# Semaphore hand-off of the Winograd operand sums from the Vector engine to the Tensor engine in the output projection

A Trainium2 kernel in raw Bass, reviewed for correctness before it was run.

## The reference

~~~python
import math
import jax
import jax.numpy as jnp
from jax import lax
import numpy as np
D_MODEL = 1024
BATCH = 1
SEQ = 1024
DEPTH = 1
DEC_BATCH = 8
DEC_SEQ = 4
PAST_LEN = 8192
PAGE_SIZE = 128
S5_WIDTH = D_MODEL // 4
S5_GROUP = 16
S5_GROUPS = S5_WIDTH // S5_GROUP
S5_STATE = 64
S5_DT_MIN = 1e-3
S5_DT_MAX = 1e-1
RW_WIDTH = D_MODEL // 2
RW_HEAD = 64
RW_HEADS = RW_WIDTH // RW_HEAD
RW_DECAY_LORA = 32
RW_AAA_LORA = 32
RW_GATE_LORA = 64
RW_COLS = 3 * RW_WIDTH + RW_DECAY_LORA + RW_AAA_LORA + RW_GATE_LORA
RW_SPLITS = (RW_WIDTH, 2 * RW_WIDTH, 3 * RW_WIDTH, 3 * RW_WIDTH + RW_DECAY_LORA,
             3 * RW_WIDTH + RW_DECAY_LORA + RW_AAA_LORA)
RW_GN_EPS = 1e-5 * RW_HEAD
HG_WIDTH = D_MODEL // 4
HG_HEAD = 64
HG_HEADS = HG_WIDTH // HG_HEAD
HG_CHUNK = 16
HG_GATE_FLOOR = 1e-30
N_BRANCH = 3
IN_COLS = S5_WIDTH + RW_COLS + 4 * HG_WIDTH + N_BRANCH * D_MODEL
IN_SPLITS = (S5_WIDTH, S5_WIDTH + RW_COLS, S5_WIDTH + RW_COLS + HG_WIDTH,
             S5_WIDTH + RW_COLS + 2 * HG_WIDTH, S5_WIDTH + RW_COLS + 3 * HG_WIDTH,
             S5_WIDTH + RW_COLS + 4 * HG_WIDTH)
D_FF = 256 * ((8 * D_MODEL // 3 + 255) // 256)
CONV_W = 3
RMS_EPS = 1e-6
F32 = jnp.float32
kernel_name = 'hybrid_s5_rwkv7_hgrn2_convffn_step'
def rms_norm(x, g):
    xf = x.astype(F32)
    return xf * lax.rsqrt(jnp.mean(xf * xf, axis=-1, keepdims=True) + RMS_EPS) * g.astype(F32)
def modulate(x, g, shift, scale):
    return rms_norm(x, g) * (1.0 + scale[:, None, :]) + shift[:, None, :]
def _complex_affine_combine(e1, e2):
    a1r, a1i, b1r, b1i = e1
    a2r, a2i, b2r, b2i = e2
    return (a2r * a1r - a2i * a1i, a2r * a1i + a2i * a1r,
            a2r * b1r - a2i * b1i + b2r, a2r * b1i + a2i * b1r + b2i)
def s5_mixer(u, s_prev, lam_re, lam_im, log_dt, b_re, b_im, c_re, c_im, d_skip, w_glu, b_glu):
    n, l, _ = u.shape
    ug = u.astype(F32).reshape(n, l, S5_GROUPS, S5_GROUP)
    lr = lam_re.astype(F32)
    li = lam_im.astype(F32)
    dt = jnp.exp(log_dt.astype(F32))[:, None]
    mag = jnp.exp(lr * dt)
    ar = mag * jnp.cos(li * dt)
    ai = mag * jnp.sin(li * dt)
    den = lr * lr + li * li
    zr = ((ar - 1.0) * lr + ai * li) / den
    zi = (ai * lr - (ar - 1.0) * li) / den
    bbr = zr[..., None] * b_re - zi[..., None] * b_im
    bbi = zr[..., None] * b_im + zi[..., None] * b_re
    er = jnp.einsum('nlgc,gpc->nlgp', ug, bbr)
    ei = jnp.einsum('nlgc,gpc->nlgp', ug, bbi)
    pr = s_prev[..., 0].astype(F32)
    pi = s_prev[..., 1].astype(F32)
    er = er.at[:, 0].add(ar * pr - ai * pi)
    ei = ei.at[:, 0].add(ar * pi + ai * pr)
    ar_t = jnp.broadcast_to(ar, er.shape)
    ai_t = jnp.broadcast_to(ai, ei.shape)
    _, _, sr, si = lax.associative_scan(_complex_affine_combine, (ar_t, ai_t, er, ei), axis=1)
    y = jnp.einsum('nlgp,gcp->nlgc', sr, c_re) - jnp.einsum('nlgp,gcp->nlgc', si, c_im)
    y = y.reshape(n, l, S5_WIDTH) + d_skip * u
    y = jax.nn.gelu(y)
    y = y * jax.nn.sigmoid(y @ w_glu + b_glu)
    return y, jnp.stack([sr[:, -1], si[:, -1]], axis=-1)
def rwkv7_mixer(p, shift_prev, s_prev, mu, w0, w2, a0, a2, g2, k_k, k_a, r_k, ln_w, ln_b):
    n, l, _ = p.shape
    p = p.astype(F32)
    p_prev = jnp.concatenate([shift_prev[:, None, :].astype(F32), p[:, :-1]], axis=1)
    xm = p + (p_prev - p) * mu
    r, k, v, wd, ad, gd = jnp.split(xm, RW_SPLITS, axis=-1)
    w = -jax.nn.softplus(-(w0 + jnp.tanh(wd) @ w2)) - 0.5
    decay = jnp.exp(-jnp.exp(w))
    a = jax.nn.sigmoid(a0 + ad @ a2)
    g = jax.nn.sigmoid(gd) @ g2
    def hd(t):
        return t.reshape(n, l, RW_HEADS, RW_HEAD)
    kk = hd(k * k_k)
    kk = kk / jnp.maximum(jnp.sqrt(jnp.sum(kk * kk, axis=-1, keepdims=True)), 1e-12)
    k = hd(k * (1.0 + (a - 1.0) * k_a))
    r, v, decay, a = hd(r), hd(v), hd(decay), hd(a)
    seq = tuple(jnp.moveaxis(t, 1, 0) for t in (r, decay, k, v, -kk, kk * a))
    def step(s, inp):
        r_t, w_t, k_t, v_t, a_t, b_t = inp
        sa = jnp.einsum('nhvk,nhk->nhv', s, a_t)
        s = (s * w_t[:, :, None, :] + sa[..., None] * b_t[:, :, None, :]
             + v_t[..., None] * k_t[:, :, None, :])
        return s, jnp.einsum('nhvk,nhk->nhv', s, r_t)
    s_last, y = lax.scan(step, s_prev.astype(F32), seq)
    y = jnp.moveaxis(y, 0, 1)
    mean = jnp.mean(y, axis=-1, keepdims=True)
    var = jnp.mean(jnp.square(y - mean), axis=-1, keepdims=True)
    y = ((y - mean) * lax.rsqrt(var + RW_GN_EPS)).reshape(n, l, RW_WIDTH) * ln_w + ln_b
    bonus = jnp.sum(r * k * r_k, axis=-1, keepdims=True) * v
    y = (y + bonus.reshape(n, l, RW_WIDTH)) * g
    return y, p[:, -1], s_last
def hgrn2_mixer(q, f, i, og, s_prev, lower, norm_g):
    n, l, _ = q.shape
    lower = lower.astype(F32)
    sig_f = jax.nn.sigmoid(f.astype(F32))
    fgate = lower + (1.0 - lower) * sig_f
    log_f = jnp.log(jnp.maximum(fgate, HG_GATE_FLOOR))
    k = 1.0 - fgate
    q = jax.nn.silu(q.astype(F32))
    pad = (-l) % HG_CHUNK
    nc = (l + pad) // HG_CHUNK
    def to_blocks(t):
        t = t.reshape(n, l, HG_HEADS, HG_HEAD)
        t = jnp.pad(t, ((0, 0), (0, pad), (0, 0), (0, 0)))
        return t.reshape(n, nc, HG_CHUNK, HG_HEADS, HG_HEAD).transpose(1, 0, 3, 2, 4)
    causal = jnp.tril(jnp.ones((HG_CHUNK, HG_CHUNK), dtype=bool))[:, :, None]
    def step(s, blk):
        qc, kc, vc, gc = blk
        b = jnp.cumsum(gc, axis=2)
        o_inter = jnp.einsum('nhtk,nhkv->nhtv', qc * jnp.exp(b), s)
        diff = b[:, :, :, None, :] - b[:, :, None, :, :]
        dec = jnp.where(causal, jnp.exp(jnp.where(causal, diff, 0.0)), 0.0)
        att = jnp.einsum('nhtk,nhsk,nhtsk->nhts', qc, kc, dec)
        o_intra = jnp.einsum('nhts,nhsv->nhtv', att, vc)
        b_end = b[:, :, -1]
        s = (jnp.exp(b_end)[..., None] * s
             + jnp.einsum('nhsk,nhsv->nhkv', kc * jnp.exp(b_end[:, :, None, :] - b), vc))
        return s, o_inter + o_intra
    blocks = tuple(to_blocks(t) for t in (q, k, i.astype(F32), log_f))
    s_last, o = lax.scan(step, s_prev.astype(F32), blocks)
    o = o.transpose(1, 0, 3, 2, 4).reshape(n, nc * HG_CHUNK, HG_HEADS, HG_HEAD)[:, :l]
    o = o * lax.rsqrt(jnp.mean(o * o, axis=-1, keepdims=True) + RMS_EPS)
    o = o.reshape(n, l, HG_WIDTH) * norm_g * jax.nn.sigmoid(og)
    return o, s_last
def causal_dwconv(buf, w, b, l):
    out = b + w[0] * buf[:, 0:l]
    for j in range(1, CONV_W):
        out = out + w[j] * buf[:, j:j + l]
    return out
def run_trunk(x, c, st_s5, st_shift, st_rw, st_hg, st_conv, lower, final_g, prm):
    n, l, _ = x.shape
    cs = jax.nn.silu(c.astype(F32))
    h_res = x.astype(F32)
    out_s5, out_shift, out_rw, out_hg, out_conv = [], [], [], [], []
    for layer in range(DEPTH):
        p = {name: arr[layer] for name, arr in prm.items()}
        mod = cs @ p['w_ada'] + p['b_ada']
        sh1, sc1, gt1, sh2, sc2, gt2 = jnp.split(mod, 6, axis=-1)
        h = modulate(h_res, p['g_mix'], sh1, sc1)
        z = h @ p['w_in']
        u_a, p_b, q_c, f_c, i_c, og_c, gate_logits = jnp.split(z, IN_SPLITS, axis=-1)
        y_a, s5_new = s5_mixer(u_a, st_s5[layer], p['s5_lambda_re'], p['s5_lambda_im'],
                               p['s5_log_dt'], p['s5_b_re'], p['s5_b_im'], p['s5_c_re'],
                               p['s5_c_im'], p['s5_d'], p['s5_w_glu'], p['s5_b_glu'])
        y_b, shift_new, rw_new = rwkv7_mixer(p_b, st_shift[layer], st_rw[layer], p['rw_mu'],
                                             p['rw_w0'], p['rw_w2'], p['rw_a0'], p['rw_a2'],
                                             p['rw_g2'], p['rw_k_k'], p['rw_k_a'], p['rw_r_k'],
                                             p['rw_ln_w'], p['rw_ln_b'])
        y_c, hg_new = hgrn2_mixer(q_c, f_c, i_c, og_c, st_hg[layer], lower[layer], p['hg_norm'])
        gates = jax.nn.sigmoid(gate_logits).reshape(n, l, N_BRANCH, D_MODEL)
        merged = (gates[:, :, 0] * (y_a @ p['w_lift_a'])
                  + gates[:, :, 1] * (y_b @ p['w_lift_b'])
                  + gates[:, :, 2] * (y_c @ p['w_lift_c']))
        h_res = h_res + gt1[:, None, :] * (merged @ p['w_out'])
        h2 = modulate(h_res, p['g_ffn'], sh2, sc2)
        up = h2 @ p['w_up']
        buf = jnp.concatenate([st_conv[layer].astype(F32), up], axis=1)
        conv = causal_dwconv(buf, p['conv_w'], p['conv_b'], l)
        a_ff, b_ff = jnp.split(conv, 2, axis=-1)
        h_res = h_res + gt2[:, None, :] * ((jax.nn.gelu(a_ff) * b_ff) @ p['w_down'])
        out_s5.append(s5_new)
        out_shift.append(shift_new)
        out_rw.append(rw_new)
        out_hg.append(hg_new)
        out_conv.append(buf[:, -(CONV_W - 1):])
    y = rms_norm(h_res, final_g).astype(x.dtype)
    return y, (jnp.stack(out_s5), jnp.stack(out_shift), jnp.stack(out_rw),
               jnp.stack(out_hg), jnp.stack(out_conv))
def setup_inputs(seed: int = 0) -> dict:
    keys = iter(jax.random.split(jax.random.key(seed), 64))
    def nrm(shape, std):
        return std * jax.random.normal(next(keys), shape, F32)
    def unif(shape, lo, hi):
        return jax.random.uniform(next(keys), shape, F32, lo, hi)
    L = DEPTH
    d_in = D_MODEL ** -0.5
    n_idx = jnp.arange(S5_STATE, dtype=F32)
    return {
        'x_prompt': nrm((BATCH, SEQ, D_MODEL), 1.0),
        'x_sample': nrm((DEC_BATCH, DEC_SEQ, D_MODEL), 1.0),
        'c_prompt': nrm((BATCH, D_MODEL), 1.0),
        'c_sample': nrm((DEC_BATCH, D_MODEL), 1.0),
        'state_s5': nrm((L, DEC_BATCH, S5_GROUPS, S5_STATE, 2), 0.2),
        'state_rwkv_shift': nrm((L, DEC_BATCH, RW_COLS), 1.0),
        'state_rwkv': nrm((L, DEC_BATCH, RW_HEADS, RW_HEAD, RW_HEAD), 0.3),
        'state_hgrn': nrm((L, DEC_BATCH, HG_HEADS, HG_HEAD, HG_HEAD), 0.5),
        'state_ffn_conv': nrm((L, DEC_BATCH, CONV_W - 1, 2 * D_FF), 1.0),
        'w_ada': nrm((L, D_MODEL, 6 * D_MODEL), 0.5 * d_in),
        'b_ada': nrm((L, 6 * D_MODEL), 0.01),
        'g_mix': 1.0 + nrm((L, D_MODEL), 0.1),
        'g_ffn': 1.0 + nrm((L, D_MODEL), 0.1),
        'w_in': nrm((L, D_MODEL, IN_COLS), d_in),
        's5_lambda_re': -0.5 + nrm((L, S5_GROUPS, S5_STATE), 0.01),
        's5_lambda_im': math.pi * n_idx + nrm((L, S5_GROUPS, S5_STATE), 0.01),
        's5_log_dt': unif((L, S5_GROUPS), math.log(S5_DT_MIN), math.log(S5_DT_MAX)),
        's5_b_re': nrm((L, S5_GROUPS, S5_STATE, S5_GROUP), (2 * S5_GROUP) ** -0.5),
        's5_b_im': nrm((L, S5_GROUPS, S5_STATE, S5_GROUP), (2 * S5_GROUP) ** -0.5),
        's5_c_re': nrm((L, S5_GROUPS, S5_GROUP, S5_STATE), 0.5),
        's5_c_im': nrm((L, S5_GROUPS, S5_GROUP, S5_STATE), 0.5),
        's5_d': nrm((L, S5_WIDTH), 0.5),
        's5_w_glu': nrm((L, S5_WIDTH, S5_WIDTH), S5_WIDTH ** -0.5),
        's5_b_glu': nrm((L, S5_WIDTH), 0.01),
        'rw_mu': unif((L, RW_COLS), 0.0, 1.0),
        'rw_w0': unif((L, RW_WIDTH), -6.0, 1.0),
        'rw_w2': nrm((L, RW_DECAY_LORA, RW_WIDTH), 0.1),
        'rw_a0': nrm((L, RW_WIDTH), 0.5),
        'rw_a2': nrm((L, RW_AAA_LORA, RW_WIDTH), 0.1),
        'rw_g2': nrm((L, RW_GATE_LORA, RW_WIDTH), RW_GATE_LORA ** -0.5),
        'rw_k_k': 0.85 + nrm((L, RW_WIDTH), 0.1),
        'rw_k_a': 1.0 + nrm((L, RW_WIDTH), 0.1),
        'rw_r_k': nrm((L, RW_HEADS, RW_HEAD), 0.1),
        'rw_ln_w': 1.0 + nrm((L, RW_WIDTH), 0.1),
        'rw_ln_b': nrm((L, RW_WIDTH), 0.01),
        'hg_lb': nrm((L, HG_WIDTH), 1.0),
        'hg_norm': 1.0 + nrm((L, HG_WIDTH), 0.1),
        'w_lift_a': nrm((L, S5_WIDTH, D_MODEL), S5_WIDTH ** -0.5),
        'w_lift_b': nrm((L, RW_WIDTH, D_MODEL), RW_WIDTH ** -0.5),
        'w_lift_c': nrm((L, HG_WIDTH, D_MODEL), HG_WIDTH ** -0.5),
        'w_out': nrm((L, D_MODEL, D_MODEL), d_in),
        'w_up': nrm((L, D_MODEL, 2 * D_FF), d_in),
        'conv_w': nrm((L, CONV_W, 2 * D_FF), CONV_W ** -0.5),
        'conv_b': nrm((L, 2 * D_FF), 0.01),
        'w_down': nrm((L, D_FF, D_MODEL), D_FF ** -0.5),
        'final_g': 1.0 + nrm((D_MODEL,), 0.1),
    }
def reference(x_prompt, x_sample, c_prompt, c_sample, state_s5, state_rwkv_shift, state_rwkv,
              state_hgrn, state_ffn_conv, w_ada, b_ada, g_mix, g_ffn, w_in, s5_lambda_re,
              s5_lambda_im, s5_log_dt, s5_b_re, s5_b_im, s5_c_re, s5_c_im, s5_d, s5_w_glu,
              s5_b_glu, rw_mu, rw_w0, rw_w2, rw_a0, rw_a2, rw_g2, rw_k_k, rw_k_a, rw_r_k,
              rw_ln_w, rw_ln_b, hg_lb, hg_norm, w_lift_a, w_lift_b, w_lift_c, w_out, w_up,
              conv_w, conv_b, w_down, final_g):
    prm = {
        'w_ada': w_ada, 'b_ada': b_ada, 'g_mix': g_mix, 'g_ffn': g_ffn, 'w_in': w_in,
        's5_lambda_re': s5_lambda_re, 's5_lambda_im': s5_lambda_im, 's5_log_dt': s5_log_dt,
        's5_b_re': s5_b_re, 's5_b_im': s5_b_im, 's5_c_re': s5_c_re, 's5_c_im': s5_c_im,
        's5_d': s5_d, 's5_w_glu': s5_w_glu, 's5_b_glu': s5_b_glu,
        'rw_mu': rw_mu, 'rw_w0': rw_w0, 'rw_w2': rw_w2, 'rw_a0': rw_a0, 'rw_a2': rw_a2,
        'rw_g2': rw_g2, 'rw_k_k': rw_k_k, 'rw_k_a': rw_k_a, 'rw_r_k': rw_r_k,
        'rw_ln_w': rw_ln_w, 'rw_ln_b': rw_ln_b, 'hg_norm': hg_norm,
        'w_lift_a': w_lift_a, 'w_lift_b': w_lift_b, 'w_lift_c': w_lift_c, 'w_out': w_out,
        'w_up': w_up, 'conv_w': conv_w, 'conv_b': conv_b, 'w_down': w_down,
    }
    lbp = jax.nn.softmax(hg_lb.astype(F32), axis=0)
    lower = jnp.cumsum(lbp, axis=0) - lbp[0]
    nb = x_prompt.shape[0]
    z_s5 = jnp.zeros((DEPTH, nb) + state_s5.shape[2:], F32)
    z_shift = jnp.zeros((DEPTH, nb) + state_rwkv_shift.shape[2:], F32)
    z_rw = jnp.zeros((DEPTH, nb) + state_rwkv.shape[2:], F32)
    z_hg = jnp.zeros((DEPTH, nb) + state_hgrn.shape[2:], F32)
    z_conv = jnp.zeros((DEPTH, nb) + state_ffn_conv.shape[2:], F32)
    y_prompt, (s5_p, shift_p, rw_p, hg_p, conv_p) = run_trunk(
        x_prompt, c_prompt, z_s5, z_shift, z_rw, z_hg, z_conv, lower, final_g, prm)
    y_sample, (s5_s, shift_s, rw_s, hg_s, conv_s) = run_trunk(
        x_sample, c_sample, state_s5, state_rwkv_shift, state_rwkv, state_hgrn, state_ffn_conv,
        lower, final_g, prm)
    return (y_prompt, y_sample, s5_p, shift_p, rw_p, hg_p, conv_p, s5_s, shift_s, rw_s, hg_s, conv_s)
_drawn_inputs = setup_inputs
def setup_inputs(seed=0):
    import zlib
    import numpy as np
    out = dict(_drawn_inputs(seed))
    spreads = {}
    factors = {'s5_lambda_re': 11.768,
     's5_b_glu': 64.0,
     'rw_ln_w': 6.179,
     'rw_ln_b': 64.0,
     'hg_norm': 5.686,
     'conv_b': 22.431,
     's5_w_glu': 3.284}
    for name, (base, spread) in spreads.items():
        noise = np.random.default_rng([zlib.crc32(name.encode()), seed]).standard_normal(out[name].shape)
        drawn = base * np.exp(spread * noise) if base else spread * noise
        out[name] = jnp.asarray(drawn.astype(out[name].dtype))
    for name, factor in factors.items():
        out[name] = (out[name] * factor).astype(out[name].dtype)
    return out
~~~

## The kernel before

This version failed with a data race:

~~~text
RaceCondition: Single-core race (core 0)
READ(hT) without proper synchronization with prior op WRITE(hT) which is DVE instruction #978, but this READ is only synchronized with DVE instructions through #977.
Prior Instruction I-16502 : DVE TensorTensor wait:S[mg_ready]>=9 out=[dt.float32@hT_set+3696:[[8448, 128], [1, 528]]] in=[dt.float32@arena_set+18416:[[24220, 128], [1, 528]], dt.float32@arena_set+14192:[[24220, 128], [1, 528]]] op=AluOpType.subtract  update:S[dve_step]++1
Current Instruction I-9741 :  PE Matmult out=[dt.float32@ps_set+2048:[[4096, 128], [1, 264]]] in=[dt.float32@hT_set+3696:[[8448, 128], [1, 264]], dt.float32@W_set+1664:[[8192, 128], [1, 128]]] start_tensor_calc=False stop_tensor_calc=True tile_size=(128, 128) tile_position=(0, 0) 
~~~

Parts that the change does not touch are left out, as marked.

~~~python
import math
from contextlib import ExitStack
import concourse.bass as bass
from concourse import mybir
F32 = mybir.dt.float32
BF16 = mybir.dt.bfloat16
ALU = mybir.AluOpType
ACT = mybir.ActivationFunctionType
MUL, ADD, SUB, MAX = ALU.mult, ALU.add, ALU.subtract, ALU.max
P = 128
D = 1024
KT = D // P
TP = 1024
NS, LS = 8, 4
TS = NS * LS
T = TP + TS
DS = 4
MP = TP // DS
M = T // DS
G, GW = 3, T // 3
NSEQ = 1 + NS
SW = 256
NJ = 8
RC = 1664
RT = RC // P
HW = 256
FF = 2816
FT = FF // P
RCH = 64
NC = TP // RCH
DC = slice(TP, T)
RN = TP // RCH + 1
LEVELS = 6
C_DECAY = math.exp(-0.5)
TWO_PI_HI = 6.28125
TWO_PI_LO = 2 * math.pi - 6.28125
ROUND = 12582912.0
PI_SAFE = 3.1415925
RMS_EPS = 1e-6
GN_EPS = 1e-5 * 64
HT = T // 2
HG = HT // 2
PRODUCTS = 7
N_SMALL = 24
HK0 = 4
HALVES = ((0, 10), (10, 22))
ROWS = (
# ... lines 48 to 71 left out
def trunk(nc, I, O):
    ctx = ExitStack()
    def sb(name, shape, dt=F32):
        return ctx.enter_context(nc.sbuf_tensor(name, shape, dt))
    with ctx:
        XQ = 9
        hT = sb("hT", [P, KT, T])
        Y = sb("Y", [P, KT, T])
        W = sb("W", [P, 2, 4096])
        PAR = sb("PAR", [P, 3, P])
        MOD = sb("MOD", [P, 48, NSEQ])
        GSC = sb("GSC", [P, 2, KT, NSEQ])
# ... lines 84 to 102 left out
        AR = 24220
# ... lines 104 to 112 left out
        ps = ctx.enter_context(nc.psum_tensor("ps", [P, 8, 512], F32))
        pb = [ps[:, i, :] for i in range(8)]
        sems = {}
        def sem(name):
            if name not in sems:
                sems[name] = ctx.enter_context(nc.semaphore(name))
# ... lines 119 to 140 left out
        FIR = carve(0, NJ, DS, 32)
        wglu = carve(1024, 2, SW)
        ZH = carve(2112, 4, 2, T)
        fine, coarse = ZH[:, 2, 0, 0:1024], ZH[:, 2, 1, 0:64]
        U4 = carve(11328, NJ, M)
        SS = carve(13440, 2, NJ, M + 1)
        BB = carve(13440, 2, NJ, DS, 32)
        C0 = carve(15488, 2, NJ, 32)
        BRI = carve(16000, 2, NJ, 16)
        CRI = carve(16256, 2, 2, 2, 64)
        BBt = carve(16768, 2, NJ, 16)
        CB = carve(17024, 2, NJ, 16)
        CT = carve(17280, 2, NJ, 16)
# ... lines 154 to 158 left out
        GY = carve(21840, 2, NJ, DS, 32)
# ... lines 160 to 163 left out
        KS = carve(10560, T)
# ... lines 165 to 168 left out
        HK = carve(14816, T)
# ... lines 170 to 174 left out
        Z = [carve(1065 * i, 1065) for i in range(4)]
# ... lines 176 to 180 left out
        LA, KA = carve(11940, 16, 2, RCH), carve(13988, 16, 2, RCH)
        X, XT = carve(16164, 16, RCH), carve(17188, 16, RCH)
# ... lines 183 to 191 left out
        PC = carve(22628, 16 + NS)
# ... lines 193 to 197 left out
        WS, AS, CW, KK = (carve(17188 + T * i, T) for i in range(4))
# ... lines 199 to 201 left out
        SR = C1[:, 0:512].rearrange("p (a b) -> p a b", a=8)
        SO = C1[:, 0:576].rearrange("p (a b) -> p a b", a=9)
        MG = carve(10496, KT, T)
# ... lines 205 to 208 left out
        UL = 2 + T + 6 * NS
# ... lines 210 to 224 left out
        Y_BOTH = 3
# ... lines 226 to 293 left out
        gates = nc.dram_tensor("gates", [24, P, T], F32, kind="Internal").ap()
        xres = nc.dram_tensor("xres", [KT, P, T], F32, kind="Internal").ap()
# ... lines 296 to 324 left out
        def in_two(x):
            return x.rearrange("p (g t) -> p g t", g=2)
        M11, M12, M21, M22 = (MG[:, 4 * a:4 * a + 4, HT * b:HT * (b + 1)] for a in range(2) for b in range(2))
        hflat = hT[:, :, :].rearrange("p a b -> p (a b)")
        MT2, MT3, MT1 = (four(hflat[:, 2112 * i:2112 * (i + 1)]) for i in range(3))
        MT4 = M12
        SM = [S124[0], [four(hflat[:, 6336 + 512 * i:6848 + 512 * i]) for i in range(3)]]
        part = [Yf[:, HT * i:HT * (i + 1)] for i in range(3)]
# ... lines 333 to 355 left out
        def down_in(half, a, b, k0, k1):
            K = down_k(half)
# ... lines 358 to 373 left out
        def down_blocks(half, c):
            K = down_k(half)
# ... lines 376 to 387 left out
        DOWN_SUMS = 21
# ... lines 389 to 538 left out
        def _(pool):
# ... lines 540 to 560 left out
            for h in range(2):
# ... lines 562 to 575 left out
                for l in range(LEVELS):
                    B = 1 << l
# ... lines 578 to 606 left out
            for h in range(2):
                ct, st = prompt(j4(ctab, h)), prompt(j4(stab, h))
                A = [coarse[:, r, 4 * h:4 * h + 4, :].unsqueeze(3).to_broadcast([P, 4, 4, 64]) for r in range(2)]
                B = [fine[:, r, 4 * h:4 * h + 4, :].unsqueeze(2).to_broadcast([P, 4, 4, 64]) for r in range(2)]
# ... lines 611 to 673 left out
        def _(pe):
# ... lines 675 to 1329 left out
                m.then_inc(sem("sum_done"), 1)
                give("sum_ev", 3, 4, 5)
                take(0, 1, 2)
                for g in range(G):
                    m = mm(pb[g][:, 0:GW], Lw[64:128, P * j:P * (j + 1)], Lx[64:128, gcol(g)])
                m.then_inc(sem("sum_done"), 1)
                give("sum_ev", 0, 1, 2)
                gates(84, 96)
                pe.wait_ge(sem("dds_ev"), j + 1)
                take(6)
                for n in range(NS):
                    m = heads(lambda hp: mm(pb[6][hp, 64 * n:64 * n + 64], Sout[hp, n, :], idS[hp, :]))
                m.then_inc(sem("so_done"), 1)
                give("rw_rows", 6)
                take(7)
                heads(lambda hp: mm(pb[7][hp, 0:64], Sb[hp, 15, :], idS[hp, :])).then_inc(sem("so_done"), 1)
                give("rw_rows", 7)
            def shift_rows(*parts):
                pe.wait_ge(sem("sho_ready"), RT)
                for b in parts:
                    take(6 + b % 2)
                    for q in range(4 if b < 3 else 1):
                        m = turn(pb[6 + b % 2][0:NSEQ, P * q:P * (q + 1)], shO[:, 4 * b + q, :])
                    m.then_inc(sem("sh_turned"), 1)
                    give("sh_rows", 6 + b % 2)
            for n in range(KT):
                i = index[("lift", n // 4)]
                if n % 4 == 0:
                    arrived(i)
                for br, (off, nk, y0) in enumerate(((0, 2, 0), (1024, 4, 2), (3072, 2, 6))):
                    b = 3 * ((3 * n + br + 1) % 2)
                    take(b, b + 1, b + 2)
                    w = wslot(i, off, nk, 512)
                    for g in range(G):
                        for k in range(nk):
                            m = mm(pb[b + g][:, 0:GW], w[:, k, P * (n % 4):P * (n % 4 + 1)], Y[:, y0 + k, gcol(g)],
                                   k == 0, k == nk - 1)
                    m.then_inc(sem("gemm_done"), 1)
                    give("lift_ev", b, b + 1, b + 2)
                if n < 2:
                    shift_rows(2 * n, 2 * n + 1)
            def multiply(b, A, B, first=True, last=True):
                for g in range(2):
                    for k in range(4):
                        m = mm(pb[b + g][:, 0:HG], A[:, k, :], B[:, k, HG * g:HG * (g + 1)], first and k == 0, last and k == 3)
                m.then_inc(sem("gemm_done"), 1)
            one2, acc2 = sq2[:, 0, :], sq2[:, 1, :]
            def squared(src, half, first=False, last=False):
                for g in range(2 * half, 2 * half + 2):
                    m = mm(pb[4 + g][:, 0:HG], ones[:], src[:, HG * g:HG * (g + 1)], first, last)
                if last:
                    m.then_inc(sem("sq_done"), 1)
            for r in range(4):
                arrived(index[("out", r // 2)])
                A11, A12, A21, A22 = out_blocks(r)
                S1, S2, S4 = SM[r % 2]
                x, y, z = out_slots(r)
                if r == 0:
                    pe.wait_ge(sem("mg_ready"), 4)
                take(x, x + 1)
                multiply(x, A11, M11, True, False)
                if r == 0:
                    pe.wait_ge(sem("mg_ready"), KT + 1)
                pe.wait_ge(sem("s_sums"), 4 * r + 2)
                take(y, y + 1)
                multiply(y, S2, MT2)
                pe.wait_ge(sem("p12_ev"), r + 1)
                multiply(x, A12, M21, False, True)
                pe.wait_ge(sem("s_sums"), 4 * r + 3)
                take(z, z + 1)
                multiply(z, A21, MT3)
                pe.wait_ge(sem("res_ev"), 7 * r + 1)
                multiply(y, S1, MT1, True, False)
                if r == 0:
                    pe.wait_ge(sem("mg_ready"), KT + 2)
                pe.wait_ge(sem("res_ev"), 7 * r + 2)
                multiply(x, A22, MT4)
                if r == 3:
                    pe.wait_ge(sem("acc_ready"), 1)
                    pe.wait_ge(sem("res_ev"), 7 * r + 3)
                    take(6, 7)
                    squared(acc2, 0, True)
                    squared(acc2, 1, True)
                pe.wait_ge(sem("s_sums"), 4 * r + 4)
                pe.wait_ge(sem("res_ev"), 7 * r + 4)
                multiply(y, S4, M22, False, True)
                for b, at in ((x, 5), (y, 6), (z, 3)):
                    last_read[b] = last_read[b + 1] = ("res_ev", 7 * r + at)
            readers["res_ev"] = 28
            pe.wait_ge(sem("ysq_ready"), 5)
            squared(rstd2, 0, last=True)
            pe.wait_ge(sem("ysq_ready"), 6)
            squared(rstd2, 1)
            pe.wait_ge(sem("ysq_ready"), 7)
            squared(one2, 1, last=True)
            last_read[4] = last_read[5] = ("rs_ready", 12)
            last_read[6] = last_read[7] = ("rs_ready", 13)
            def last_rows(n):
                pe.wait_ge(sem("cob_made"), 4 * (n + 1))
                take(7)
                for q in range(4):
                    m = turn(pb[7][0:18, P * q:P * (q + 1)], cob[:, q, :])
                m.then_inc(sem("cob_turned"), 1)
                give("conv_rows", 7)
            def pair(r):
                A11, A12, A21, A22 = blocks(r)
                S1, S2, S4 = S124[r % 2]
                x, y, z = slots(r)
                if r == 0:
                    pe.wait_ge(sem("hp_ready"), HK0 + 4)
                take(x, x + 1)
                multiply(x, A11, B11, True, False)
                if r == 0:
                    pe.wait_ge(sem("hp_ready"), HK0 + KT)
                    pe.wait_ge(sem("p12_ev"), p12_of(r, 1))
                    multiply(x, A12, B21, False, True)
                take(y, y + 1)
                pe.wait_ge(sem("s_sums"), 16 + 4 * r + 2)
                if r == 0:
                    pe.wait_ge(sem("h_ready"), 6)
                multiply(y, S2, BT2)
                if r:
                    pe.wait_ge(sem("p12_ev"), p12_of(r, 1))
                    multiply(x, A12, B21, False, True)
                take(z, z + 1)
                pe.wait_ge(sem("s_sums"), 16 + 4 * r + 3)
                if r == 0:
                    pe.wait_ge(sem("h_ready"), 7)
                multiply(z, A21, BT3)
                pe.wait_ge(sem("comb"), 5 * r + 1)
                multiply(y, S1, BT1, True, False)
                pe.wait_ge(sem("p12_ev"), p12_of(r, 2))
                if r == 0:
                    pe.wait_ge(sem("h_ready"), 8)
                multiply(x, A22, BT4)
                pe.wait_ge(sem("s_sums"), 16 + 4 * r + 4)
                pe.wait_ge(sem("comb"), 5 * r + 3)
                multiply(y, S4, B22, False, True)
                for b, at in ((x, 4), (y, 5), (z, 2)):
                    last_read[b] = last_read[b + 1] = ("comb", 5 * r + at)
            def token_sums(b, x, first, last, *tiles):
                for i in tiles:
                    n = xrows(i)
                    m = mm(pb[b][0:n, i:i + 1], sq3[:, x, P * i:P * i + n], ones[:, 0:1], first and i == tiles[0], last)
# ... lines 1474 to 1485 left out
            def down_pair(half, c):
                m0, m1 = HALVES[half]
                K = down_k(half)
# ... lines 1489 to 1584 left out
        def _(act):
# ... lines 1586 to 1636 left out
            V = lambda k: s5v[:, k, :]
# ... lines 1638 to 1827 left out
                copy(shrow2[0:NSEQ, 512 * b:512 * b + n], pb[6 + b % 2][0:NSEQ, 0:n]).then_inc(sem("sh_rows"), 1)
            for k in range(3):
                act.wait_ge(sem(f"gate_saved{k}"), 16 * 24)
            for r in range(4):
                x, y, z = out_slots(r)
                act.wait_ge(sem("gemm_done"), out_product(r, 1))
                if r:
                    act.wait_ge(sem("res_ev"), 7 * r)
                copy(in_two(part[0]), ps[:, x:x + 2, 0:HG]).then_inc(sem("p12_ev"), 1)
            nc.scalar.preload_act_table_set("natural_log_exp_and_others")
            halves = (slice(0, HT), slice(HT, T))
            def square(dst, k, half):
                nc.scalar.activation(dst[:, halves[half]], xT[:, k, halves[half]], ACT.Square).then_inc(sem("ysq_ready"), 1)
            def half_root(half):
                act.wait_ge(sem("sq_done"), 2 + half)
                b = 4 + 2 * half
                step(nc.scalar.activation(in_two(rstd2[:, halves[half]]), ps[:, b:b + 2, 0:HG], ACT.Ln,
                                          scale=1.0 / D, bias=eps[:]))
                nc.scalar.activation(rstd2[:, halves[half]], rstd2[:, halves[half]], ACT.Exp, scale=-0.5)\
                    .then_inc(sem("rs_ready"), 1)
            act.wait_ge(sem("acc_ready"), 2)
            square(rstd2, KT - 1, 0)
            act.wait_ge(sem("acc_ready"), 3)
            square(rstd2, KT - 1, 1)
            half_root(0)
            act.wait_ge(sem("res_ev"), 28)
            square(sq2[:, 0, :], KT - 2, 1)
            half_root(1)
            act.wait_ge(sem("gsc_ready"), 2)
            for a, cols in enumerate((slice(0, HT), slice(HT, TP))):
                for k in range(KT):
                    if a and k == 4:
                        x, y, z = slots(0)
                        act.wait_ge(sem("gemm_done"), product(0, 1))
                        copy(corner(0, 0, 1), ps[:, x:x + 2, 0:HG]).then_inc(sem("p12_ev"), 1)
                    act.wait_ge(sem("xn_ready"), KT + KT * a + k + 1)
                    nc.scalar.activation(hT[:, k, cols], hT[:, k, cols], ACT.Identity, scale=GSC[:, 1, k, 0:1],
                                         bias=MOD[:, 24 + k, 0:1]).then_inc(sem("hp_ready"), 1)
            def rows_out(n):
                act.wait_ge(sem("cob_turned"), n + 1)
                if n >= 2:
                    act.wait_ge(sem(f"conv_stored{n % 2}"), 64 * (n // 2))
                copy(cvr[0:18, n % 2, :], pb[7][0:18, :]).then_inc(sem("conv_rows"), 1)
            def decode_rows(r):
                n, s = r // 2, r % 2
                act.wait_ge(sem("conv_turned"), n + 1)
                act.wait_ge(sem("comb"), 5 * (r + 1))
                for a in range(2):
                    u = Uab[2 * s + a]
                    src = 2 * s + a
                    copy(dec_of(u)[:, :, 0:2], pb[6][:, 16 * src:16 * src + 16].rearrange("p (n r) -> p n r", r=2))
                    copy(dec_of(u)[:, :, 2:], u[:, 2 + TP:2 + T].rearrange("p (n t) -> p n t", t=LS))\
                        .then_inc(sem("u_in"), 1)
                act.wait_ge(sem("u_in"), 2 * (r + 1))
            def state_rows(r):
                n, s = r // 2, r % 2
                if n and not s:
                    rows_out(n - 1)
                for a in range(2):
                    u = Uab[2 * s + a]
                    src = 2 * s + a
                    copy(cob[:, src, 0:2], u[:, TP:TP + 2])
                    copy(cob[:, src, 2:18].rearrange("p (n r) -> p n r", r=2), dec_of(u)[:, :, 4:6])\
                        .then_inc(sem("cob_made"), 1)
                act.wait_ge(sem("cob_made"), 2 * (r + 1))
            def gelu(p):
                act.wait_ge(sem("conv_a"), p + 1)
                f = FFh[:, p - (0 if p < HALVES[0][1] else HALVES[1][0]), :]
                nc.scalar.activation(f, f, ACT.Gelu_apprx_tanh).then_inc(sem("gelu_done"), 1)
            act.wait_ge(sem("mg_ready"), KT + 3)
            for half, (m0, m1) in enumerate(HALVES):
                for r in range(m0, m1):
                    x, y, z = slots(r)
                    turned = r > m0 and r % 2 == 1
                    if r > m0:
                        decode_rows(r - 1)
                    if r:
                        act.wait_ge(sem("gemm_done"), product(r, 1))
                        if r >= 2:
                            act.wait_ge(sem("u_used"), 2 * (r - 1))
                        copy(corner(r, 0, 1), ps[:, x:x + 2, 0:HG]).then_inc(sem("p12_ev"), 1)
                    if r > m0:
                        state_rows(r - 1)
                    if turned:
                        gelu(r - 1)
                    act.wait_ge(sem("gemm_done"), product(r, 3))
                    copy(corner(r, 0, 0), ps[:, x:x + 2, 0:HG]).then_inc(sem("p12_ev"), 1)
                    if turned:
                        gelu(r)
                decode_rows(m1 - 1)
                state_rows(m1 - 1)
                for c in range(4):
                    x, y, z = slots(m1 + c)
                    act.wait_ge(sem("gemm_done"), down_product(half, c, 1))
                    act.wait_ge(sem("res_ev"), down_ev(half, c, 0))
                    copy(in_two(down_part(half)[0]), ps[:, x:x + 2, 0:HG]).then_inc(sem("p12_ev"), 1)
                    if half and c == 1:
                        rows_out(FT // 2 - 1)
            def y_out(i, half):
                n = xrows(i)
                act.wait_ge(sem("y_turned"), 2 * i + half + 1)
                nc.scalar.activation(yrow[0:n, i, 512 * half:512 * (half + 1)], pb[2 * ((i + 1) % 3) + half][0:n, :], ACT.Copy,
                                     scale=rs9[0:n, i:i + 1]).then_inc(sem("y_right"), 1)
            root(rs9[:, 0:4], 12)
            act.wait_ge(sem("rs_ready"), 14)
            for i in range(Y_BOTH):
                for half in range(2):
                    y_out(i, half)
            root(rs9[:, 4:XQ], 13, preload=False)
            act.wait_ge(sem("rs_ready"), 15)
            for i in range(Y_BOTH, XQ):
                y_out(i, 1)
        @block.vector
        def _(dve):
            counts = {}
            v = nc.vector
            def step(ins, name="dve_step"):
                counts[name] = counts.get(name, 0) + 1
                ins.then_inc(sem(name), 1)
                dve.wait_ge(sem(name), counts[name])
            bank3 = lambda b: ps[:, b:b + 3, 0:GW]
            three = lambda x: x[:, 0:T].rearrange("p (g t) -> p g t", g=G)
            words = mybir.dt.uint32
            dec4 = lambda x: x.rearrange("p (n t) -> p n t", t=LS)
            def tt(out, a, b, op):
                return v.tensor_tensor(out, a, b, op)
            def stt(out, a, s, b, op0, op1):
                return v.scalar_tensor_tensor(out=out, in0=a, scalar=s, in1=b, op0=op0, op1=op1)
            def x_out(*tiles):
                for i in tiles:
                    n = xrows(i)
                    for half in range(2):
                        b = 2 * (i % 3) + half
                        dve.wait_ge(sem("x_turned"), 2 * i + half + 1)
                        step(v.tensor_copy(xT[:, 4 * half:4 * half + 4, P * i:P * i + n],
                                           pb[b][:, :].rearrange("p (q t) -> p q t", q=4)[:, :, 0:n]), "x_ev")
            step(v.memset(xrs, 1.0))
            x_out(0, 1, 2, 3, 4, 5)
            dve.wait_ge(sem("x_squared"), XQ)
# ... lines 1967 to 2047 left out
            V = lambda k: s5v[:, k, :]
# ... lines 2049 to 2084 left out
            WR, WI = 14, 19
# ... lines 2086 to 2147 left out
            for gi in range(2):
                hp = slice(64 * gi, 64 * gi + 64)
                step(v.tensor_copy(CT[hp].rearrange("p r (a b) c -> p (r a) b c", a=2), cps[hp, :, :, gi, :]),
                     "dve_step" if gi == 0 else "ct_ev")
            dve.wait_ge(sem("ct_turned"), 2)
            step(v.tensor_copy(ddv.rearrange("p (a q) -> p a q", a=2), pb[7][:, 0:8].rearrange("p (q a) -> p a q", a=2)), "ct_ev")
# ... lines 2154 to 2169 left out
            for a in range(2):
# ... lines 2171 to 2173 left out
                for p_ in range(DS):
                    qp, o = slice(32 * p_, 32 * p_ + 32), DS - 1 - p_
                    if p_:
                        step(v.tensor_copy(FIR[qp, js, o + 1:DS, :], kern[qp, :, 1:p_ + 1, :]))
                    step(tt(FIR[qp, js, o, :], kern[qp, :, 0, :], dI[qp, js, :], ADD), "ct_ev" if p_ == DS - 1 else "dve_step")
            dve.wait_ge(sem("tab_ready"), 2)
            tab = lambda x, h: x[:, 4 * M * h:4 * M * (h + 1)]
# ... lines 2181 to 2238 left out
            def carried(t):
# ... lines 2240 to 2246 left out
                for c in range(1, NC):
                    step(stt(Sc[:, c, :], Sc[:, c - 1, :], E6[:, c:c + 1], u[:, pos(c)], MUL, ADD),
                         "hg_states" if c == NC - 1 else "dve_step")
                step(tt(Sdo[:].rearrange("p n v -> p (n v)"), Sdo[:].rearrange("p n v -> p (n v)"), pb[5], ADD), "u_ev")
            def scaled(t):
# ... lines 2252 to 2257 left out
                for i in range(2):
                    half = slice(TP // 2 * i, TP // 2 * (i + 1))
                    part = lambda x: x[:, half].rearrange("p (c t) -> p c t", t=RCH)
                    step(stt(y[:, 0:TP].rearrange("p (c i t) -> p i c t", i=2, t=RCH)[:, i], part(wide(0)),
                             par("hg_norm", t), part(Hn), MUL, MUL), "o_ev" if i else "dve_step")
                step(tt(y, y, ZH[:, 3, t, :], MUL), "hg_done")
            dve.wait_ge(sem("y5_done"), NJ)
# ... lines 2265 to 2287 left out
            def mix(z, tile, tmp, dst, name):
# ... lines 2289 to 2295 left out
                for i, (o, a, b) in enumerate(zip(dst, flat(tmp), zcur(z))):
                    if len(o.shape) == 3 and len(a.shape) == 2:
                        a, b = (x.rearrange("p (c t) -> p c t", t=RCH) for x in (a, b))
                    step(stt(o, a, par("rw_mu", tile), b, MUL, ADD), name if i else "dve_step")
            dve.wait_ge(sem("z_ev"), 11 * G)
            mix(Z[0], 12, Kc, flat(Lx), "lora_mixed")
# ... lines 2302 to 2313 left out
            for j in range(4):
# ... lines 2315 to 2405 left out
                step(tt(dX, dX, idS[:], ADD))
                step(tt(dXT, dLK[:, 0, 0, :], m_lt[:, 0, :], MUL))
                step(tt(dXT, dXT, idS[:], ADD))
                step(tt(dLT, dLK[:, 0, 0, :], m_lt[:, 1, :], MUL), "dec_made")
                step(v.tensor_copy(GTs[:, :, 0:TS], pb[1][:, 320:320 + P].rearrange("p (a t) -> p a t", a=2)[:, :, 0:TS]), "dec_made")
                dve.wait_ge(sem("ry_done"), 2 * j + 1)
                y = Y[:, 2 + j, :]
                for par_ in range(2):
                    step(v.tensor_copy(y[:, 0:TP].rearrange("p (c a t) -> p a c t", a=2, t=RCH)[:, par_],
                                       pb[2 + par_].rearrange("p (c t) -> p c t", t=RCH)), "ry_ev" if par_ else "dve_step")
                seqs = m4[:, :].unsqueeze(2).to_broadcast([P, NS, RCH])
                over = lambda x: x.unsqueeze(1).to_broadcast([P, NS, RCH])
                dve.wait_ge(sem("dec_copied"), 3 * j + 1)
                step(tt(Vm[:], over(dT[:, 0, :]), seqs, MUL))
                dve.wait_ge(sem("dec_done"), 7 * j + 6)
                step(tt(dXT, pb[1][:, 0:64], dXT, ADD), "dec_made")
                dve.wait_ge(sem("dec_done"), 7 * j + 7)
                step(v.tensor_copy(Ub, pb[4][:, 0:64]))
                step(tt(Um[:], over(Ub), seqs, MUL))
                step(v.memset(flag[:], 0.0), "dec_made")
                dve.wait_ge(sem("dds_done"), j + 1)
                f8 = lambda x: x.rearrange("p c t -> p (c t)")
                step(tt(f8(Sout[:]), pb[5], f8(Sin[:]), ADD))
                step(tt(Sout[:], Sout[:], PC[:, 16:16 + NS].unsqueeze(2).to_broadcast([P, 8, RCH]), MUL), "dds_ev")
                dve.wait_ge(sem("ry_done"), 2 * (j + 1))
                y = Y[:, 2 + j, :]
                step(tt(y[:, TP:T], pb[0][:, 0:TS], GTs[:, 1, 0:TS], ADD), "ry_ev")
                dve.wait_ge(sem("sum_done"), 7 * j + 5)
                step(stt(three(C1), bank3(0), -1.0 / 64, three(y), MUL, ADD), "sum_ev")
                step(v.memset(SPc, 0.0), "centred")
                dve.wait_ge(sem("sum_done"), 7 * j + 6)
                step(v.tensor_scalar(three(Kc), bank3(3), 1.0 / 64, GN_EPS, MUL, ADD), "sum_ev")
                root(5 + 2 * j)
                step(tt(C1, C1, Kc, MUL))
                step(v.tensor_scalar(C1, C1, par("rw_ln_w", j), par("rw_ln_b", j), MUL, ADD))
                step(tt(C1, C1, T2, ADD))
                dve.wait_ge(sem("sum_done"), 7 * j + 7)
                step(tt(three(y), bank3(0), three(C1), MUL), "sum_ev")
                step(v.memset(SPc, 0.0), "rw_done")
            def four_sums(blocks_, S, lo, hi, name="s_sums"):
                A11, A12, A21, A22 = blocks_
                S1, S2, S4 = S
                for o, a, b, op in ((S1, A21, A22, ADD), (S2, S1, A11, SUB), (A21, A11, A21, SUB), (S4, A12, S2, SUB))[lo:hi]:
                    step(tt(o, a, b, op), name)
            def out_sums(r, lo, hi):
                i = index[("out", r // 2)]
                dve.wait_ge(sem(f"w_in{i % 2}"), loads[i])
                four_sums(out_blocks(r), SM[r % 2], lo, hi)
            dve.wait_ge(sem("rw_stored"), 256)
            for n in range(KT):
                for br in range(3):
                    u = 3 * n + br
                    dve.wait_ge(sem("gemm_done"), signals[index[("lift", 0)]] + u + 1)
                    dve.wait_ge(sem(f"sg_in{br}"), 16 * (n + 1))
                    gt, lift = sg[:, br, :] if n else hT[:, br, :], bank3(3 * ((u + 1) % 2))
                    if br == 0:
                        step(tt(three(MG[:, n, :]), lift, three(gt), MUL), "lift_ev")
                        step(v.memset(flag[:], 0.0), "sg_used")
                    else:
                        step(tt(three(gt), lift, three(gt), MUL), "lift_ev")
                        step(tt(MG[:, n, :], MG[:, n, :], gt, ADD), "sg_used")
                step(v.memset(flag[:], 0.0), "mg_ready")
                if n == 6:
                    out_sums(0, 0, 4)
                if n < 4:
                    step(tt(MT1[:, n], M12[:, n], M11[:, n], SUB))
                else:
                    k = n - 4
                    step(tt(MT2[:, k], M22[:, k], MT1[:, k], SUB), "mg_ready" if k == 3 else "dve_step")
                    step(tt(MT3[:, k], M22[:, k], M12[:, k], SUB))
                    step(tt(MT4[:, k], MT2[:, k], M21[:, k], SUB), "mg_ready" if k == 3 else "dve_step")
            dve.wait_ge(sem("mod_rest"), 8)
            scales(1)
            def sums(r, lo, hi):
                i = index[("up", 2 * (r // 2))]
                dve.wait_ge(sem(f"w_in{i % 2}"), loads[i])
                four_sums(blocks(r), S124[r % 2], lo, hi)
            def down_sums(half, c, lo, hi):
                i = index[("down", (HALVES[half][0], c))]
                dve.wait_ge(sem(f"w_in{i % 2}"), loads[i])
                four_sums(down_blocks(half, c), down_s(half, c), lo, hi, "dn_sums")
            def conv(r, a):
                s, p = r % 2, 2 * (r // 2) + a
                u = Uab[2 * s + a]
                f = FFh[:, p - (0 if p < HALVES[0][1] else HALVES[1][0]), :]
                c = Cb if s else f
                ch = FT * s + p
                for o, src in ((c[:, 0:TP], [u[:, k:k + TP] for k in range(3)]),
                               (dec4(c[:, TP:T]), [dec_of(u)[:, :, k:k + LS] for k in range(3)])):
                    if len(o.shape) == 3:
                        dve.wait_ge(sem("u_in"), 2 * r + a + 1)
                    for k in range(3):
                        wk = par(f"conv_w{k}", ch)
                        if k == 0:
                            ins = v.tensor_scalar(o, src[k], wk, par("conv_b", ch), MUL, ADD)
                        else:
                            ins = stt(o, src[k], wk, o, MUL, ADD)
                        step(ins, "u_used" if k == 2 and len(o.shape) == 3 else "dve_step")
                if s:
                    dve.wait_ge(sem("gelu_done"), p + 1)
                    step(tt(f, f, Cb, MUL), "ff_ready")
                else:
                    step(v.memset(res_t[:, 0:1], 0.0), "conv_a")
            def combined(r, x, out, a, b, op):
                dve.wait_ge(sem("gemm_done"), product(r, x))
                step(tt(out, a, ps[:, b:b + 2, 0:HG], op), "comb")
            dve.wait_ge(sem("x_in0"), 64 + 16 * KT)
            def second_half(home, gt, from_):
                d, x = dec4(res_t[:]), home[:, HT:TP]
                step(stt(x, from_[:, 0:TP - HT], gt[:, 0:1], x, MUL, ADD))
                step(tt(d, dec4(from_[:, TP - HT:HT]), gt[:, 1:].unsqueeze(2).to_broadcast([P, NS, LS]), MUL))
                return tt(home[:, TP:T], home[:, TP:T], res_t[:], ADD)
            def first_half(home, gt, from_):
                x = in_two(home[:, 0:HT])
                return stt(x, from_, gt[:, 0:1], x, MUL, ADD)
            for r in range(4):
                x, y, z = (ps[:, b:b + 2, 0:HG] for b in out_slots(r))
                u2, v_, c22 = (in_two(a) for a in part)
                m = 2 * r
                dve.wait_ge(sem("p12_ev"), r + 1)
                dve.wait_ge(sem("gemm_done"), out_product(r, 2))
                step(tt(u2, u2, y, ADD), "res_ev")
                dve.wait_ge(sem("gemm_done"), out_product(r, 3))
                step(first_half(xT[:, m, :], MOD[:, 16 + m, :], x), "res_ev")
                if r == 3:
                    one, acc = sq2[:, 0, 0:HT], sq2[:, 1, 0:HT]
                    step(tt(one, xT[:, m, 0:HT], xT[:, m, 0:HT], MUL))
                    step(tt(acc, acc, one, ADD), "acc_ready")
                dve.wait_ge(sem("gemm_done"), out_product(r, 4))
                step(tt(v_, u2, z, ADD), "res_ev")
                if r < 3:
                    out_sums(r + 1, 0, 2)
                else:
                    sums(0, 0, 2)
                dve.wait_ge(sem("gemm_done"), out_product(r, 5))
                step(tt(c22, v_, y, ADD), "res_ev")
                if r < 3:
                    out_sums(r + 1, 2, 4)
                else:
                    sums(0, 2, 4)
                dve.wait_ge(sem("gemm_done"), out_product(r, 6))
                step(tt(v_, v_, x, SUB), "res_ev")
                step(first_half(xT[:, m + 1, :], MOD[:, 17 + m, :], v_), "acc_ready" if r == 3 else "dve_step")
                step(second_half(xT[:, m + 1, :], MOD[:, 17 + m, :], part[2]), "acc_ready" if r == 3 else "dve_step")
                dve.wait_ge(sem("gemm_done"), out_product(r, 7))
                step(tt(u2, u2, y, ADD), "res_ev")
# ... lines 2552 to 2613 left out
            padded()
            step(v.memset(res_t[:, 0:1], 0.0), "mg_ready")
            for half, (m0, m1) in enumerate(HALVES):
                K = down_k(half)
# ... lines 2618 to 2648 left out
                for k in range(K - 2, K):
                    step(tt(down_t2(half, k, k + 1), down_in(half, 1, 1, k, k + 1), down_t1(half, k, k + 1), SUB),
                         "dn_sums" if k == K - 1 else "dve_step")
                step(tt(down_t3(half, 0, K), down_in(half, 1, 1, 0, K), down_in(half, 0, 1, 0, K), SUB), "dn_sums")
                for c in range(4):
# ... lines 2654 to 2664 left out
def build(nc, args):
    I = dict(zip(_INS, args[:len(_INS)]))
    O = dict(zip(("y_p", "y_s", "s5_p", "sh_p", "rw_p", "hg_p", "cv_p", "s5_s", "sh_s", "rw_s", "hg_s", "cv_s"),
                 args[len(_INS):]))
    trunk(nc, I, O)
_INS = ['x_prompt', 'x_sample', 'c_prompt', 'c_sample', 'state_s5', 'state_rwkv_shift', 'state_rwkv', 'state_hgrn',
# ... lines 2671 to 2674 left out
_OUTS = [((1, 1024, 1024), 'float32'), ((8, 4, 1024), 'float32'),
# ... lines 2676 to 2679 left out
def kernel(**inputs):
# ... lines 2681 to 2686 left out
    for name in _INS:
        a = _np.ascontiguousarray(inputs[name])
        arrays[f"in_{name}_dram"] = a
        args.append(nc.dram_tensor(f"in_{name}_dram", a.shape, _mybir.dt.from_np(a.dtype), kind="ExternalInput").ap())
    for i, (shape, dtype) in enumerate(_OUTS):
        dt = _mybir.dt.from_np(_np.dtype(dtype))
        args.append(nc.dram_tensor(f"out_{i}_dram", shape, dt, kind="ExternalOutput").ap())
# ... lines 2694 to 2697 left out
~~~

## The change

The output projection runs as seven half-size products per pair of row tiles, and the Vector engine prepares the operand sums MT1 to MT4 while the last lift products finish. The change gives the last tile of MT3 its own increment of `mg_ready`, and the Tensor engine waits for that count before the product that reads MT3. Later counts on the same semaphore move up by one, for the MT4 product and for the Scalar engine's wait on the padded buffers. The Tensor engine can still start each product as soon as its own operand is complete.

~~~diff
--- before.py
+++ after.py
@@ -1395,14 +1395,16 @@
                 multiply(y, S2, MT2)
                 pe.wait_ge(sem("p12_ev"), r + 1)
                 multiply(x, A12, M21, False, True)
                 pe.wait_ge(sem("s_sums"), 4 * r + 3)
+                if r == 0:
+                    pe.wait_ge(sem("mg_ready"), KT + 2)
                 take(z, z + 1)
                 multiply(z, A21, MT3)
                 pe.wait_ge(sem("res_ev"), 7 * r + 1)
                 multiply(y, S1, MT1, True, False)
                 if r == 0:
-                    pe.wait_ge(sem("mg_ready"), KT + 2)
+                    pe.wait_ge(sem("mg_ready"), KT + 3)
                 pe.wait_ge(sem("res_ev"), 7 * r + 2)
                 multiply(x, A22, MT4)
                 if r == 3:
                     pe.wait_ge(sem("acc_ready"), 1)
@@ -1893,9 +1895,9 @@
             def gelu(p):
                 act.wait_ge(sem("conv_a"), p + 1)
                 f = FFh[:, p - (0 if p < HALVES[0][1] else HALVES[1][0]), :]
                 nc.scalar.activation(f, f, ACT.Gelu_apprx_tanh).then_inc(sem("gelu_done"), 1)
-            act.wait_ge(sem("mg_ready"), KT + 3)
+            act.wait_ge(sem("mg_ready"), KT + 4)
             for half, (m0, m1) in enumerate(HALVES):
                 for r in range(m0, m1):
                     x, y, z = slots(r)
                     turned = r > m0 and r % 2 == 1
@@ -2471,9 +2473,9 @@
                     step(tt(MT1[:, n], M12[:, n], M11[:, n], SUB))
                 else:
                     k = n - 4
                     step(tt(MT2[:, k], M22[:, k], MT1[:, k], SUB), "mg_ready" if k == 3 else "dve_step")
-                    step(tt(MT3[:, k], M22[:, k], M12[:, k], SUB))
+                    step(tt(MT3[:, k], M22[:, k], M12[:, k], SUB), "mg_ready" if k == 3 else "dve_step")
                     step(tt(MT4[:, k], MT2[:, k], M21[:, k], SUB), "mg_ready" if k == 3 else "dve_step")
             dve.wait_ge(sem("mod_rest"), 8)
             scales(1)
             def sums(r, lo, hi):
~~~

## The check

The check is the build for the chip, then a run in the instruction-level simulator with its race detector on. The run must end, and the outputs must be finite and agree with the reference within bounds. The ways it can end:

A. it passes
B. a data race: two accesses to the same memory (SBUF, PSUM or DRAM) that nothing orders, a PSUM bank conflict among them
C. a semaphore race: a wait that different increments can meet, or an increment or clear that is not ordered with a wait and can change what the wait sees
D. deadlock or hang: instructions wait on each other for ever, whether the build finds the cycle, the simulator stops, or the run times out
E. NaN or inf turns up in an output or on the way
F. wrong values: finite, but they differ from the reference by more than the check allows
G. a read of memory that was never written or still holds another tile's data, or an access out of bounds
H. the build refuses the kernel: no space, an operand or instruction that the hardware rules do not allow, or a check of the builder such as low-precision accumulation
I. the chip stops the program with an error

## The review, before the run

**The reported race.** The matmul reads `hT` at 3696. MT3 is `hflat[:, 2112:4224]`, so 3696 = 2112 + 3·528 is MT3's tile k = 3. Its writer is `tt(MT3[:, k], M22[:, k], M12[:, k], SUB)`. In the old code that step incremented only `dve_step`, while the Tensor engine had waited for KT + 1, which is MT2's last tile and one instruction earlier. This matches the message: synchronised through #977, writer #978.

**Counts of `mg_ready`, with KT = 8.**
- The `flag` memset at the end of each n gives 1 to 8.
- At n = 7, MT2 k = 3 gives 9, MT3 k = 3 gives 10 and MT4 k = 3 gives 11.
- The memset of `res_t` after `padded()` gives 12.

The old Scalar wait was KT + 3 = 11 and the old total was 8 + 2 + 1 = 11, so no left-out step increments the semaphore before that point.

**Waits against these counts.**
- `mg_ready` ≥ 4 before A11·M11: MG tiles 0 to 3 are complete. Safe.
- ≥ 9 before S2·MT2: MT2 is complete. All of M21 is also complete at 8, which covers A12·M21. Safe.
- ≥ 10 before A21·MT3: this is exactly the writer that was missing. Tiles 0 to 2 are older in the same engine, and each `step` waits for its own completion.
- ≥ 11 before A22·MT4. Safe; `res_ev` ≥ 1 already implies it, since the Vector engine issues that step later.
- The Scalar engine's ≥ 12 still means the memset after `padded()`.

Only the Vector engine is seen to increment `mg_ready`, and it does so in order. No different increment can meet a wait.

**Deadlock.** The Vector engine waits for nothing from the Tensor engine between MT2, MT3 and MT4 of k = 3. Counts 10 and 11 therefore arrive whatever the Tensor engine holds. The new wait stands before `take(z, z + 1)` and holds no bank that the Vector engine needs for those sums.

**Overlap of the operand buffers.** MT2, MT3 and MT1 fill `hflat` 0 to 6336, and SM[1] lies at 6336 to 7872, so they are disjoint. The first gates sit in `hT[:, 0:3]`, 0 to 3168, and are consumed at n = 0, before MT2 and MT3 are written at n ≥ 4. MT4 overwrites M12 = `MG[:, 0:4, 528:1056]`, which no product reads directly. MT1 and MT3 read M12 before the write. M11 occupies the other columns.

**Weights and sums.** A21 is rewritten in place, and its product waits for `s_sums` ≥ 4r + 3. S2 waits for 4r + 2 and S4 for 4r + 4. SM alternates by r % 2. The refill at r + 1 follows `out_product(r, 4)`, when all products of r − 1 are finished.

**PSUM reuse.** y restarts for S1·MT1 only after `res_ev` 7r + 1, the read of S2·MT2. x restarts after 7r + 2. S4·M22 accumulates after 7r + 4, the read of the partial sum. `part[0]` is refilled after `res_ev` 7r. The order holds for every r.

**Norm after the projection.** Half 0 of `rstd2` is overwritten only after `sq_done` ≥ 2, and half 1 after 3. `one2`'s second half is written after `res_ev` 28. With the earlier increments these waits imply, the counts agree.

**Numerics.** The arithmetic is unchanged, and no dtype or shape changes.

**Least trust.** The first concern is any left-out wait on `mg_ready` at KT + 2 or KT + 3 that was not shifted. Such a wait would now pass one step early. The second is code that the earlier stop kept from running: the up projection takes a different product order for r = 0 (A12·B21 before S2·BT2). It therefore relies on `product` and on the calls of `combined`, which are not shown, to give the Vector engine the right count for y. The Scalar engine's waits shown there are compatible: `product(0, 1)` precedes the first copy, and `product(0, 3)` comes after x is complete under either order. Nothing visible contradicts the helpers.

Chances: A 0.70, B 0.16, C 0.02, D 0.04, E 0.01, F 0.04, G 0.01, H 0.01, I 0.01.

Forecast: A

## The result

The version passed the check.

## Why

**The race that stopped the earlier version.** The failing matmul reads `hT` at 3696. MT3 is `hflat[:, 2112:4224]`, and 2112 + 3·528 = 3696 is its tile k = 3, written at n = 7.

In the earlier code that write raised only `dve_step`. Before `multiply(z, A21, MT3)` the Tensor engine had waited for `mg_ready` ≥ KT + 1 = 9, which is MT2's last tile, one Vector instruction earlier. The message gives the same picture: write #978, synchronised through #977.

The other wait in front of the product did not help. `s_sums` ≥ 3 comes from `out_sums(0, 0, 4)`, which runs at n = 6, before MT3's last tile exists. `res_ev` ≥ 1 does cover MT3, but the Tensor engine takes it only after that product.

**What orders it now.** MT3's k = 3 step increments `mg_ready`, and the Tensor engine waits for KT + 2 before `take(z, z + 1)`. The eight memsets give 1 to 8, then MT2 gives 9, MT3 gives 10 and MT4 gives 11. The tool line `wait:S[mg_ready]>=9` on the old MT3 write confirms the first nine: it is the Vector engine's own count after MT2. The older MT3 tiles are covered because `step` waits for each instruction in turn.

**The counts that moved.**
- MT4's wait is now KT + 3 = 11. Left at 10 it would have been met by MT3, yet `res_ev` ≥ 1 just above it already follows MT4 in Vector order. That slip would not have raced by itself (not run).
- The Scalar engine's wait is now KT + 4 = 12, the memset after `padded()`. Left at 11 it would have been met by MT4, and that wait would no longer have ordered the Scalar engine after `padded()`. Whether another wait would have covered this is not settled (not run).
- The increment is tied to `k == 3`. Given to every k, it would have brought the count to 9 by the memset at n = 6 (seven memsets and two MT3 tiles). The wait before S2·MT2 could then pass before MT2's last tile is written (not run).

**No cycle.** In code order the Tensor engine issues all lift products before the loop over r. The Vector engine's waits at n = 7 need those products and the gate loads, and between MT2, MT3 and MT4 of k = 3 it needs nothing from the Tensor engine. The new wait therefore ends.

**Banks and overwritten operands.** y restarts after `res_ev` 7r + 1, x after 7r + 2, and S4·M22 accumulates after 7r + 4. MT4 replaces M12 only after MT3 has read the same tile, and no product reads M12.

**What the evidence does not settle.** The two versions differ only in four places (the new wait, the two moved counts and the new increment), and the race is gone, so the cause is well pinned. The pass covers the code after the old stopping point as a whole. It does not show which single waits there are needed.

## On a chip

No chip run is shown, so actual timing and the accuracy of the chip's own tables (Exp, Ln, Gelu) are open. The scheme reads a partial sum in y and then accumulates onto it after `res_ev` 7r + 4. The Trainium skill's page on PSUM says a synchronised read in the middle of an accumulation group is allowed, so nothing shown speaks against that step.

## The review in hindsight

The forecast was right. The deciding step was mapping address 3696 to MT3's tile k = 3 and counting `mg_ready` 9, 10, 11, 12 against each wait. It also saw that `res_ev` ≥ 1 already implies MT4, and that nothing between the three last sums waits for the Tensor engine.

One argument was weaker than it looked. "The old Scalar wait was KT + 3 = 11 and the old total was 8 + 2 + 1 = 11, so no left-out step increments" takes the old wait value to be correct, although the run of that version had stopped at the race. The printed `wait:S[mg_ready]>=9` on the Vector instruction was firmer ground: it fixes the count through MT2, and the lines from there to MT4 are all shown. Only the last step to 12 then rests on inference.

The doubt about the up projection's product order for r = 0 was reasonable to keep, since `product` and the calls of `combined` are left out above. The pass closes it.

## What to carry to other kernels

When a race report names a write just one instruction beyond the one that is synchronised, turn the address into a tile and look for the step that raises only the engine's private semaphore. When an increment is added in the middle of a shared count, recount every later wait on that semaphore, on every engine, and note which waits are backed by another. Check that the increment fires once, on the last tile, because one per tile can let an earlier wait pass too soon.
